# A change to a kernel

A Trainium2 kernel in raw Bass. Each change is traced through the code before it is run; then its result is given, and at the end why.

## The inputs

From the reference program:

~~~python
D_MODEL = 2048
BATCH = 1
SEQ = 256
DEPTH = 1
MEM_LEN = 256
RWKV_HEADS = 16
RWKV_HEAD_DIM = 64
RWKV_WIDTH = RWKV_HEADS * RWKV_HEAD_DIM
ATT_Q_HEADS = 16
ATT_KV_HEADS = 4
ATT_HEAD_DIM = 64
ATT_WIDTH = ATT_Q_HEADS * ATT_HEAD_DIM
ATT_KV_WIDTH = ATT_KV_HEADS * ATT_HEAD_DIM
MIX_WIDTH = RWKV_WIDTH + ATT_WIDTH
WINDOW = 128
BLOCK = 128
DECAY_RANK = 96
ICLR_RANK = 96
VRES_RANK = 64
GATE_RANK = 256
GN_EPS = 64e-5
RWKV_COLS = 3 * RWKV_WIDTH + 2 * DECAY_RANK + 2 * ICLR_RANK + GATE_RANK
IN_COLS = RWKV_COLS + ATT_WIDTH + 2 * ATT_KV_WIDTH
N_BUCKETS = 32
MAX_DISTANCE = 128
XATT_HEADS = 4
XATT_HEAD_DIM = 128
XATT_WIDTH = XATT_HEADS * XATT_HEAD_DIM
N_GROUPS = 4
EXPERTS_PER_GROUP = 8
TOP_K = 2
D_EXPERT = 512
EPS = 1e-6
NEG_INF = -1e30
kernel_name = "hymba_rwkv7_swa_hmoe_encoder"
~~~

The reference program's inputs, by name, type and shape:

~~~text
x: float32 [1, 256, 2048]
mem: float32 [1, 256, 2048]
w_in: float32 [1, 2048, 5248]
shift_prev: float32 [1, 3712]
shift_next: float32 [1, 3712]
decay_w0: float32 [1, 2, 1024]
decay_w2: float32 [1, 2, 96, 1024]
iclr_a0: float32 [1, 2, 1024]
iclr_a2: float32 [1, 2, 96, 1024]
gate_w2: float32 [1, 256, 1024]
vres_v0: float32 [0, 1024]
vres_w1: float32 [0, 1024, 64]
vres_w2: float32 [0, 64, 1024]
k_k: float32 [1, 1024]
k_a: float32 [1, 1024]
r_k: float32 [1, 1024]
ln_x_gain: float32 [1, 1024]
ln_x_bias: float32 [1, 1024]
att_sink: float32 [1, 16]
att_out_gain: float32 [1, 1024]
rel_bias_table: float32 [32, 16]
w_out: float32 [1, 2048, 2048]
norm_mix: float32 [1, 2048]
norm_xatt: float32 [1, 2048]
mem_norm: float32 [1, 2048]
xatt_wq: float32 [1, 2048, 512]
xatt_wk: float32 [1, 2048, 512]
xatt_wv: float32 [1, 2048, 512]
xatt_wo: float32 [1, 512, 2048]
norm_moe: float32 [1, 2048]
router_coarse_w: float32 [1, 2048, 4]
router_coarse_b: float32 [1, 4]
router_fine_w: float32 [1, 2048, 32]
router_fine_b: float32 [1, 4, 8]
expert_w_gate: float32 [1, 4, 8, 2048, 512]
expert_w_up: float32 [1, 4, 8, 2048, 512]
expert_w_down: float32 [1, 4, 8, 512, 2048]
final_norm: float32 [2048]
~~~

## The kernel

This version passes the check below. Parts that the changes do not touch are left out, as marked.

~~~python
import math
from contextlib import ExitStack
import numpy as np
import concourse.bass as bass
from concourse import mybir
F32 = mybir.dt.float32
I32 = mybir.dt.int32
ALU = mybir.AluOpType
ACT = mybir.ActivationFunctionType
AX = mybir.AxisListType
ds = bass.ds
P = 128
D, T, TB = 2048, 256, 2
KD = D // P
C = 1024
CT = C // P
# ... lines 17 to 20 left out
BAND = 3 * P
# ... lines 22 to 30 left out
NCST = 1225
# ... lines 32 to 36 left out
def constants():
# ... lines 38 to 61 left out
    return {"cst": c, "bucket": onehot, "band": np.ascontiguousarray(band)}
class Chain:
    def __init__(self, eng, sem):
        self.eng, self.sem, self.base, self.n = eng, sem, 0, 0
    def add(self, ins):
        ins.then_inc(self.sem, 1)
        self.n += 1
    def sync(self):
        self.eng.wait_ge(self.sem, self.base + self.n)
    def link(self, ins):
        self.add(ins)
        self.sync()
    def enter(self, i, per):
        self.before = self.base + self.n
# ... lines 76 to 83 left out
def encoder(nc, a, out):
    with ExitStack() as ctx:
# ... lines 86 to 92 left out
        tokA = sb("tokA", [P, TB, D])
# ... lines 94 to 99 left out
        cst = sb("cst_sb", [P, NCST])
# ... lines 101 to 106 left out
        ident = cst[:, ID:ID + P]
        tokB = sw[:].rearrange("p z c t -> p z (c t)")
        ringf = ring[:].rearrange("p s n -> p (s n)")
        tokAf = tokA[:].rearrange("p b d -> p (b d)")
# ... lines 111 to 113 left out
        def slot_d(s):
            return ring[:, s, :].rearrange("p (k n) -> p k n", n=D)
        lw = rkvf[:, 0:3 * C].rearrange("p (j c) -> p j c", j=3)
# ... lines 117 to 126 left out
        bias = late[:, 0:4 * BAND].rearrange("p (i e j) -> p i e j", i=2, e=2)
# ... lines 128 to 173 left out
        M_S1, M_S2 = (rest[:, 24 * T + C * n:24 * T + C * n + C].rearrange("p (k t) -> p k t", t=P) for n in range(2))
# ... lines 175 to 180 left out
        wr = cst[:, BO:BO + KD * NR].rearrange("p (k n) -> p k n", k=KD)
        rb = cst[:, BO + 576:BO + 576 + NR]
        gain_moe = cst[:, BO + 612:BO + 612 + KD]
# ... lines 184 to 196 left out
        sqp = st[:, 40:48]
# ... lines 198 to 201 left out
        def fin_part(b, h, n):
            o = D // 2 * n + F * h
            return tokA[:, b, o:o + F]
        idle = gg[:, 0:2, :].rearrange("p c t -> p (c t)")
        wrel = nc.dram_tensor("wrel", (AH, 512), F32)
        h_dram = nc.dram_tensor("h_dram", (T, D), F32)
# ... lines 208 to 213 left out
        RC = 3 * C
        RA = RC + 640
        stream = [(w_in[:, :, RC:RC + 384], 384), (w_in[:, :, RC + 384:RC + 640], 256), (w_in[:, :, RA + C:RA + C + F], F)]
# ... lines 217 to 220 left out
        stream += [(a["xatt_wo"].rearrange("(k p) n -> p k n", p=P), D)]
# ... lines 222 to 230 left out
        names = """x_in0 x_in1 first_std first_hn part0 part1 part2 cst_in par_in par_in_pool lora_in rel_in wrel_out bias_in0 bias_in1 x2_in mem_in gain_in route_in
        gathered h_out landed_b up_rest dn_lo dn_hi out_done zeroed prm_tr prm_ok dve_chain dve_chain2 act_chain
        sq_done ln_done std_done rw_nrm rw_vare rw_std hn_done hn_tr hn_ev_a hn_ev_v tile_mm tile_ev tile_sh lora_act
# ... lines 234 to 238 left out
        m_gate m_sil m_up m_hg m_tr m_xe m_htr m_hT m_dn m_ya m_yv r_oht r_ohtok r_vals r_pick fin_a row_sum comb added w_part gate_rest fin_o pool_step""".split()
        S = {n: sem(n) for n in names}
# ... lines 241 to 261 left out
            return home[:, F * (k - k0):F * (k - k0) + F]
        def in_k(p):
            return PLACE[p % 4].rearrange("p (k n) -> p k n", n=F)
# ... lines 265 to 271 stand in the diff
            def by(v, n):
                return v.rearrange("(r n) -> r n", n=n)
            todo = [(0, r, by(a[name], P)) for r, name in ((P_MIX, "norm_mix"), (P_XATT, "norm_xatt"), (P_MEM, "mem_norm"), (P_MOE, "norm_moe"))]
# ... lines 275 to 282 left out
                dst = plow[r:r + 1] if i == 2 else praw[r:r + src.shape[0], i, 0:src.shape[1]]
                eng.dma_start(dst, src).then_inc(S[done], 16)
        @block.sync
# ... lines 286 to 292 stand in the diff
                src, w = stream[n]
                dst = slot_d(s) if w == D else slot_k(s, w)
# ... lines 295 to 300 stand in the diff
                    sp.wait_ge(S["prm_tr"], 1)
                if n == 12:
                    sp.wait_ge(S["rw_yp"], CT)
# ... lines 304 to 309 left out
                elif n == 0:
                    for q in range(4):
                        k = slice(4 * q, 4 * q + 4)
# ... lines 313 to 327 left out
            def gate_up_halves(p, name, e):
                for h, done in ((0, HALF_SEM[p % 4]), (1, PLACE_SEM[p % 4])):
                    c = slice(SLOT // 2 * h, SLOT // 2 * h + SLOT // 2)
                    sp.dma_start(PLACE[p % 4][:, c], columns(name, e)[:, c]).then_inc(done, 16)
            def down_columns(p, e):
                v = a["wd"][e].rearrange("(h p c) n -> p h c n", h=2, p=P)
                for n, done in ((0, HALF_SEM[p % 4]), (1, PLACE_SEM[p % 4])):
                    c = slice(D // 2 * n, D // 2 * n + D // 2)
                    for h in range(2):
                        sp.dma_start(in_d(p)[:, 2 * h:2 * h + 2, c], v[:, h, :, c]).then_inc(done, 16)
            def quad(q, j0, begins=False, ends=False):
# ... lines 339 to 351 left out
                if ends:
                    sp.wait_ge(S["m_gate"], j0 + 5)
                    sp.dma_start(gain_fin, bass.AP(tensor=a["final_norm"].tensor, offset=0, ap=[[0, P], [1, D]])).then_inc(S["gain_in"], 16)
# ... lines 355 to 363 left out
            for q in range(4):
# ... lines 365 to 367 left out
                if q == 3:
                    sp.wait_ge(S["xs_tr"], XH)
                    put_ahead(2)
                    for b in range(TB):
                        sp.wait_ge(S["r_rows"], 7 + b)
                        sp.dma_start(hv[:, b], tokB[:, b]).then_inc(S["h_out"], 16)
# ... lines 374 to 389 left out
            for k in range(4):
# ... lines 391 to 394 left out
                c = slice(4 * F * k, 4 * F * k + 4 * F)
                sp.dma_start(PLACE[1][:, c], columns("wg", 2)[:, c]).then_inc(S["gate_rest"] if k < 3 else PLACE_SEM[1], 16)
            for n in range(2):
                c = slice(D // 2 * n, D // 2 * n + D // 2)
                src = a["wu"][2].rearrange("(p k r) n -> p k (r n)", p=P, r=D // F)
# ... lines 400 to 403 left out
            for n in range(2):
                c = slice(D // 2 * n, D // 2 * n + D // 2)
                src = a["wg"][3].rearrange("(p k r) n -> p k (r n)", p=P, r=D // F)
# ... lines 407 to 422 left out
            for b in range(TB):
                for n, done in ((0, "fin_a"), (1, "fin_o")):
                    q = slice(D // 2 * n, D // 2 * n + D // 2)
                    sp.wait_ge(S[done], 2 * b + 2)
                    sp.dma_start(ov[:, b, q], tokA[:, b, q]).then_inc(S["out_done"], 16)
            sp.wait_ge(S["out_done"], 16 * 4)
        @block.gpsimd
        def _(pool):
# ... lines 431 to 438 left out
            pool.wait_ge(S["hn_done"], 1)
# ... lines 440 to 447 left out
            for jq in range(8):
# ... lines 449 to 451 left out
                pool.dma_start(bias[:, jq % 2], toep).then_inc(S[f"bias_in{jq % 2}"], 16)
# ... lines 453 to 455 left out
            eye = cst[:, IC:IC + CH].unsqueeze(1).broadcast_to([P, 2, CH])
            for n in range(4 * CT):
                pool.wait_ge(S["rw_mask"], n + 1)
                pool.tensor_tensor(PRN[1][:, n % 4, :, 1, :], GB[:, n % 4, :, 0, :], eye, ALU.add).then_inc(S["rw_plus"], 1)
                if n % 4 == 3:
                    for b in range(TB):
# ... lines 462 to 476 left out
            pool.dma_start(tokA[:], a["x"].rearrange("(b p) d -> p b d", p=P)).then_inc(S["x2_in"], 16)
# ... lines 478 to 484 left out
            for n in range(8):
                q, b = n // 2, n % 2
                pool.wait_ge(S["xw_add"], n + 1)
                pool.tensor_copy(tokB[:, b, :].rearrange("p (k q) -> p k q", k=KD)[:, :, 32 * q:32 * q + 32],
                                 tokA[:, b, F * q:F * q + F].rearrange("p (q k) -> p k q", k=KD)).then_inc(S["r_rows"], 1)
            pool.wait_ge(S["r_mm"], 1)
            pool.memset(xg, 0.0).then_inc(S["zeroed"], 1)
            pool.wait_ge(S["zeroed"], 5)
            pool.wait_ge(S["h_out"], 16 * TB)
            def gather():
                pool.indirect_dma_start(xg, None, h_dram.ap(), bass.IndirectOffsetOnAxis(sidx[:, 0:1], 0),
                                        bounds_check=T - 1, oob_is_err=False).then_inc(S["gathered"], 16)
            pool.wait_ge(S["r_cnt"], 1)
            pool.wait_ge(S["m_tr"], 1)
# ... lines 499 to 519 left out
        def stat(n, k):
            return st[:, n * 6 + 2 * k:n * 6 + 2 * k + 2]
        NORMS = [(tokA, tokB, tokB, hnT, P_MIX), (memtok, memjunk, memtok, memT, P_MEM),
                 (tokA, tokB, tokB, hnT, P_XATT)]
        S_BANK = (4, 0)
        KEYS_AT = (16, 17, 22, 23)
        WO_BANK, TR_BANK = (0, 1, 2, 3, 4, 5, 0, 1), (0, 1, 2, 3, 4, 5, 2, 3)
        @block.scalar
# ... lines 528 to 534 stand in the diff
            log_and_exp()
            eps = dprm[:, 38:39]
            def squares(n, ready, value):
                src, junk = NORMS[n][0], NORMS[n][1]
                act.wait_ge(ready, value)
                for b in range(TB):
                    if n == 1 and b == 1:
                        act.wait_ge(S["sq_done"], 3)
                    A(junk[:, 0 if n == 1 else b, :], src[:, b, :], ACT.Square, accum_out=stat(n, 0)[:, b:b + 1]).then_inc(S["sq_done"], 1)
            def std(n, turn_, ready, value, width=D):
                act.wait_ge(S[ready], value)
                A(stat(n, 2), stat(n, 0), ACT.Ln, scale=1.0 / width, bias=eps).then_inc(S["ln_done"], 1)
                act.wait_ge(S["ln_done"], 2 + turn_)
                A(stat(n, 2), stat(n, 2), ACT.Exp, scale=-0.5).then_inc(S["std_done"], 1)
            def turned(n):
                dst, g = NORMS[n][3], NORMS[n][4]
                for k in range(2, KD, 4):
                    act.wait_ge(S["hn_tr"], KD // 2 * n + k // 2 + 1)
                    for c in (k, k + 1):
                        src = ps[:, k // 2, T * (c % 2):T * (c % 2) + T]
# ... lines 555 to 566 stand in the diff
                act.wait_ge(S["tile_mm"], m + 1)
                if n >= 2:
                    act.wait_ge(S["tile_sh"], n - 1)
                A(raw[0:rows_, n % 2, 1:T + 1], ps[0:rows_, m % 2, 0:T], ACT.Copy).then_inc(S["tile_ev"], 1)
            def lora_out(c):
                act.wait_ge(S["lora_mm"], c + 1)
                for z in range(2):
                    A(sw[:, z, c, :], ps[:, 2 + z, 0:T], ACT.Sigmoid, bias=prm[:, P_W0 + 8 * z + c:P_W0 + 8 * z + c + 1])
                    A(aa[:, z, c, :], ps[:, 4 + z, 0:T], ACT.Sigmoid, bias=prm[:, P_A0 + 8 * z + c:P_A0 + 8 * z + c + 1])
                A(gg[:, c, :], ps[:, 6, 0:T], ACT.Copy).then_inc(S["lora_ev"], 1)
# ... lines 577 to 583 left out
            for m in range(6, 18):
                act.wait_ge(S["tile_mm"], m)
                src = ps[:, (m - 1) % 2, 0:T]
                if m < 8:
                    A(kx[0:64, m - 6, 0, :], src[0:64], ACT.Copy)
                    A(kx[64:128, m - 6, 1, :], src[64:128], ACT.Copy).then_inc(S["tile_ev"], 1)
                elif m < 10:
                    A(vtok[:, m - 8, :], src, ACT.Copy).then_inc(S["tile_ev"], 1)
                else:
                    A(qT[:, m - 10, :], src, ACT.Copy).then_inc(S["tile_ev"], 1)
# ... lines 594 to 597 left out
            def pt_out(i):
# ... lines 599 to 601 left out
                A(probT[:, i % 2].rearrange("p e b q -> p (e b q)"), ps[:, 6 + i % 2, :], ACT.Copy).then_inc(S["pt_ev"], 1)
            def exp_scores(i):
                jq, qb = i // 2, i % 2
                act.wait_ge(S["sc_max"], i + 1)
                for e in range(2):
                    h = 8 * (jq // 4) + jq % 4 + 4 * e
                    ins = A(prob[:, i % 2, e, :], prob[:, i % 2, e, :], ACT.Exp, bias=negm[:, qb, h:h + 1],
                            accum_out=den[:, qb, h:h + 1])
                ins.then_inc(S["pr_done"], 1)
            gam = exps[:, 0:8]
            def exponential(p, n, now=False):
# ... lines 613 to 618 left out
                if n in (3, 7):
                    q = slice(0, 3) if n == 3 else slice(5, 8)
                    A(gam[:, q], exps[:, 16:19] if n == 3 else exps[:, 28:31], ACT.Exp, scale=-C0).then_inc(S["rw_exp"], 1)
                elif n < 8:
                    to, of, sign = ((E_R0, Q0, -1), (E_B0, Q0, 1), (E_A0, QA, -1), None, (E_R1, Q1, -1), (E_B1, Q1, 1), (E_A1, CS1, 1))[n]
                    A(ew[:, to], ew[:, of], ACT.Exp, scale=sign * C0)
            def key_norm(p):
                act.wait_ge(S["rw_n2e"], p + 1)
                A(ew[:, SQ], ew[:, SQ], ACT.Ln).then_inc(S["rw_nrm"], 1)
                act.wait_ge(S["rw_nrm"], 2 * p + 1)
                A(ew[:, SQ], ew[:, SQ], ACT.Exp, scale=-0.5).then_inc(S["rw_nrm"], 1)
            def head_std(p):
                act.wait_ge(S["rw_vare"], p + 1)
                A(VAR, VAR, ACT.Ln).then_inc(S["rw_std"], 1)
                act.wait_ge(S["rw_std"], 2 * p + 1)
                A(VAR, VAR, ACT.Exp, scale=-0.5).then_inc(S["rw_std"], 1)
            for j in range(24):
# ... lines 636 to 640 left out
                if j == 17:
                    act.wait_ge(S["sc_sum"], 17)
                    A(skt, skt, ACT.Exp).then_inc(S["ya_sq"], 1)
                if j == 18:
                    act.wait_ge(S["ya_done"], 18)
                    for b in range(TB):
                        A(yajunk[:, b, :], ya[:, b, :], ACT.Square, accum_out=stat(4, 0)[:, b:b + 1]).then_inc(S["ya_sq"], 1)
                if j == 20:
                    for n in range(8):
                        exponential(0, n, now=True)
                    std(4, 1, "ya_sq", 3, C)
                if j == 21:
                    key_norm(0)
            for c in range(CT):
                act.wait_ge(S["ya_tr"], c // 2 * 2 + 2)
                A(yaT[:, c, :], ps[:, 2 + c // 2, T * (c % 2):T * (c % 2) + T], ACT.Copy,
                  scale=prm[:, P_AG + c:P_AG + c + 1]).then_inc(S["ya_ev"], 1)
            def pair_(p, first, last, next_):
# ... lines 659 to 662 left out
                for g in range(4):
                    act.wait_ge(S["rw_x0"], 4 * p + g + 1)
                    A(XB[:, g], ps[:, 2 * g:2 * g + 2, 0:P], ACT.Copy)
                    A(NB[:, g, 0:P], ps[:, 2 * g, P:T], ACT.Copy).then_inc(S["rw_x0ev"], 1)
                for n in range(24):
# ... lines 668 to 673 left out
                    k = (slice(0, 3, 2), slice(0, 3), slice(0, 3), slice(0, 3), slice(1, 3), slice(1, 2))[l]
                    got = ps[:, 2 * g:2 * g + 2, 0:3 * CH].rearrange("p e (k n) -> p e k n", k=3)
                    ins = A(PRN[(l + 1) % 2][:, g, :, k], got[:, :, k], ACT.Copy)
                    if n in KEYS_AT:
                        ins = A(NB[:, g, P:F - P], ps[:, 2 * g, T:F], ACT.Copy)
# ... lines 679 to 681 left out
                for g in range(4):
                    act.wait_ge(S["rw_xf"], 4 * p + g + 1)
                    A(X[:, g].rearrange("p m e n -> p e m n"), ps[:, 2 * g:2 * g + 2, 0:P].rearrange("p e (m n) -> p e m n", m=2),
                      ACT.Copy).then_inc(S["rw_xe"], 1)
                for i in range(3):
                    for z in range(2):
                        act.wait_ge(S["rw_s"], 6 * p + 2 * i + z + 1)
                        A(SS[:, z, i % 2, :], ps[:, S_BANK[i % 2] + 2 * z, T:T + CH], ACT.Copy).then_inc(S["rw_se"], 1)
# ... lines 690 to 699 left out
            std(1, 2, "sq_done", 4)
            for r in range(KD // 2):
                act.wait_ge(S["hn_tr"], KD // 2 + r + 1)
                for c in (2 * r, 2 * r + 1):
                    src = ps[:, 0, T * (c % 2):T * (c % 2) + T]
                    ins = A(memT[:, c, :], src, ACT.Copy, scale=prm[:, P_MEM + c:P_MEM + c + 1])
                ins.then_inc(S["hn_ev_a"], 1)
            squares(2, S["op_add"], W_ADDS)
            std(2, 3, "sq_done", 6)
            for n in range(2):
                act.wait_ge(S["xk_mm"], n + 1)
                A(kxT[:, 2 * n:2 * n + 2, :].rearrange("p f t -> p (f t)"), ps[:, 0, :], ACT.Copy).then_inc(S["xk_ev"], 1)
            turned(2)
            def queries(f):
                act.wait_ge(S["xk_mm"], 3 + f)
                A(qxT[:, f, :], ps[:, f % 2, 0:T], ACT.Copy).then_inc(S["xk_ev"], 1)
            def exp_head(h):
                act.wait_ge(S["xs_max"], h + 1)
                for b in range(TB):
                    k = 2 * h + b
                    A(xp[:, h, b, :], ps[:, 2 + h % 2, T * b:T * b + T], ACT.Exp, bias=exps[:, 8 + k:9 + k], scale=XD ** -0.5,
                      accum_out=exps[:, 16 + k:17 + k]).then_inc(S["xs_exp"], 1)
            def head_turned(h):
                act.wait_ge(S["xs_tr"], h + 1)
                A(xpT[:, h].rearrange("p b t -> p (b t)"), ps[:, 4 + h % 2, :], ACT.Copy).then_inc(S["xs_trev"], 1)
            def head_out(h):
                act.wait_ge(S["xo_mm"], h + 1)
                A(oT[:, h, :], ps[:, 6 + h % 2, 0:T], ACT.Copy).then_inc(S["xo_ev"], 1)
# ... lines 728 to 739 left out
            def row_squares(n):
                q, b = n // 2, n % 2
                act.wait_ge(S["xw_add"], n + 1)
                act.wait_ge(S["sq_done"], 6 + n)
                A(row_junk, tokA[:, b, F * q:F * q + F], ACT.Square, accum_out=sqp[:, 4 * b + q:4 * b + q + 1]).then_inc(S["sq_done"], 1)
            def rows_turned(n, c0=0):
# ... lines 746 to 748 left out
                A(hnT[:, k:k + 4 - c0, P * b:P * b + P], src, ACT.Copy).then_inc(S["r_ev"], 1)
# ... lines 750 to 753 left out
                rows_turned(n - 2)
            rows_turned(5)
            rows_turned(6)
            row_squares(7)
            rows_turned(7, 2)
            std(3, 4, "row_sum", 1)
            for n in ("m_sil", "m_ya", "r_ohtok"):
                act.sem_inc(S[n], 1)
            act.wait_ge(S["r_m"], 1)
            ac.link(A(rt[:, 100:108].rearrange("p (b n) -> p b n", b=2), rt[:, 100:108].rearrange("p (b n) -> p b n", b=2), ACT.Exp))
            A(rt[:, 108:110], rt[:, 108:110], ACT.Exp).then_inc(S["r_oh"], 1)
            act.wait_ge(S["r_cntv"], 1)
            blocks = act.value_load(nblk[0:1, 0:1], min_val=1, max_val=T // CAP)
            with act.Fori(0, blocks) as b:
                def square(k, n, t, h):
                    o = 4 * t + 2 * n + h
                    return A(rows_junk[:, k % 4, :], fin_part(t, h, n), ACT.Square, accum_out=sqp[:, o:o + 1])
                def table(d):
                    duo = b * (NE // 2) + d
                    act.wait_ge(S["r_tab"], duo + 1)
                    for e in range(2):
                        for h in range(2):
                            ins = A(tab[CAP * h:CAP * h + CAP, ds(2 * d + e, 1)].rearrange("p o v -> p (o v)"),
                                    ps[CAP * e:CAP * e + CAP, 6, 3 * e:3 * e + 3], ACT.Copy)
                    ins.then_inc(S["r_tabok"], 1)
                def turned_rows(j, duo):
                    act.wait_ge(S["r_oht"], duo + 1)
                    act.wait_ge(S["comb"], 4 * j + 4)
                    for e in range(2):
                        for h in range(2):
                            ins = A(OHT[CAP * h:CAP * h + CAP, e], ps[CAP * e:CAP * e + CAP, 7, 0:T], ACT.Copy)
                    ins.then_inc(S["r_ohtok"], 1)
                def job(d, i, first=False, last=False):
# ... lines 787 to 797 left out
                    A(sil, ps[:, 0, 0:T], ACT.Silu, scale=tab[:, ds(e, 1), 2]).then_inc(S["m_sil"], 1)
                    act.wait_ge(S["comb"], 4 * j + 2)
                    act.wait_ge(S["m_dn"], 2 * j + 2)
                    A(ysb[:, 0:F], ps[:, 4, :], ACT.Copy).then_inc(S["m_ya"], 1)
                    if last:
# ... lines 803 to 808 left out
                        A(ysb[:, F:2 * F], ps[:, 5, :], ACT.Copy).then_inc(S["m_yv"], 1)
# ... lines 810 to 814 left out
                    job(d, 0)
                    job(d, 1)
                job(NE // 2 - 1, 0)
                job(NE // 2 - 1, 1, last=True)
            def last_std(t):
                one = slice(t, t + 1)
                act.wait_ge(S["row_sum"], t + 2)
                A(stat(5, 2)[:, one], stat(5, 0)[:, one], ACT.Ln, scale=1.0 / D, bias=eps).then_inc(S["ln_done"], 1)
                act.wait_ge(S["ln_done"], 7 + t)
                A(stat(5, 2)[:, one], stat(5, 2)[:, one], ACT.Exp, scale=-0.5).then_inc(S["std_done"], 1)
            for i, (n, t, h) in enumerate(FIN):
                if i < 4:
                    continue
                act.wait_ge(S["added"], blocks * (8 * NE) + (i + 1))
                square(i, n, t, h).then_inc(S["sq_done"], 1)
                if i == 6:
                    last_std(0)
            def scaled(t, h):
                A(fin_part(t, h, 0), gained[:, t, F * h:F * h + F], ACT.Copy, scale=stat(5, 2)[:, t:t + 1]).then_inc(S["fin_a"], 1)
# ... lines 834 to 841 left out
        def _(dve):
# ... lines 843 to 845 left out
            def normed(n):
                src, _, dst, _, _ = NORMS[n]
                dve.wait_ge(S["std_done"], n + 1)
                for b in range(TB):
                    ins = V.tensor_scalar(dst[:, b, :], src[:, b, :], stat(n, 2)[:, b:b + 1], None, ALU.mult)
                    if b == 0:
                        dc.add(ins)
                    else:
                        ins.then_inc(S["hn_done"], 1)
# ... lines 855 to 861 left out
                        ins = V.tensor_scalar(dst[:, c, :], src, prm[:, g + c:g + c + 1], None, ALU.mult)
                    ins.then_inc(S["hn_ev_v"], 1)
# ... lines 864 to 870 stand in the diff
            low = ps[:, 7, 208:214].rearrange("p (j i) -> p i j", i=2)
            dc.add(V.tensor_copy(prm[:, P_SP + 24:P_SP + 27], low[:, 0, :]))
# ... lines 873 to 876 left out
            dc.link(V.tensor_tensor(dprm[:, 0:30], prm[:, P_SP:P_SP + 30], prm[:, P_SN:P_SN + 30], ALU.add))
            dc.link(V.tensor_scalar(dprm[:, 0:30], dprm[:, 0:30], -1.0, 1.0, ALU.mult, ALU.add))
            dc.link(V.tensor_scalar(dprm[:, 30:38], prm[:, P_KA:P_KA + 8], -1.0, 1.0, ALU.mult, ALU.add))
            def shift(m, n, dst, col, rows_, scratch):
                dve.wait_ge(S["tile_ev"], m + 1)
                r, o = raw[0:rows_, n % 2], scratch[0:rows_, n % 2]
                dc.link(V.tensor_scalar(o, r[:, 1:T + 1], dprm[0:rows_, col:col + 1], None, ALU.mult))
                dc.link(V.scalar_tensor_tensor(o, r[:, 0:T], prm[0:rows_, P_SP + col:P_SP + col + 1], o, ALU.mult, ALU.add))
                V.scalar_tensor_tensor(dst, r[:, 2:T + 2], prm[0:rows_, P_SN + col:P_SN + col + 1], o, ALU.mult, ALU.add).then_inc(S["tile_sh"], 1)
            dve.wait_ge(S["hn_done"], 1)
# ... lines 887 to 896 left out
            def biased(i):
                jq, qb = i // 2, i % 2
                h = 8 * (jq // 4) + jq % 4
                hs = slice(h, h + 5, 4)
# ... lines 901 to 907 left out
                keys = slice(last, last - T if last >= T else None, -1)
                V.scalar_tensor_tensor(pr, ps[:, 4 + i % 2, :].rearrange("p (e j) -> p e j", e=2), 0.125,
                                       bias[:, jq % 2, :, keys], ALU.mult, ALU.add).then_inc(S["sc_sum"], 1)
                dve.wait_ge(S["sc_sum"], i + 1)
                dc.link(V.tensor_reduce(negm[:, qb, hs], pr, AX.X, ALU.max))
                dc.link(V.tensor_tensor(negm[:, qb, hs], negm[:, qb, hs], sinkb[:, hs], ALU.max))
# ... lines 914 to 928 left out
            dc.link(V.tensor_tensor(den, den, skt, ALU.add))
            dc.link(V.reciprocal(den, den))
            dve.wait_ge(S["ya_done"], 16)
            for b in range(TB):
# ... lines 933 to 940 left out
            def halves(f):
                for e in range(2):
                    f(e, slice(CH * e, CH * e + CH))
            def keys(p):
                dc.link(V.tensor_scalar(ew[:, KKR], tile_of(rkv, p + 8), of(P_KK, p), None, ALU.mult))
                V.tensor_tensor(ew[:, SQ], ew[:, KKR], ew[:, KKR], ALU.mult).then_inc(S["rw_sq"], 1)
            def sums(p, z):
                dc.add(V.tensor_tensor_scan(ew[:, CS0 + z], cst[:, SM:SM + T], tile_of(sw[:, z], p), 0.0, ALU.mult, ALU.add))
# ... lines 949 to 971 left out
            def bonus_terms(p):
                dc.sync()
                dc.link(V.tensor_tensor(ew[:, BON], ew[:, KD0], ew[:, KD1], ALU.add))
# ... lines 975 to 990 left out
            def products_bk(p, z, signal=True):
                eb = E_B0 if z == 0 else E_B1
                dc.add(V.tensor_tensor(BT[:, z, :], ew[:, KKR], ew[:, eb], ALU.mult))
                dc.link(V.tensor_tensor(KT[:, z, :], ew[:, KD0 + z], ew[:, eb], ALU.mult))
# ... lines 995 to 997 left out
                else:
                    dc.link(ins)
# ... lines 1000 to 1005 left out
            def deviation(p, src):
                dve.wait_ge(S["rw_yp"], p + 1)
                dc.link(V.scalar_tensor_tensor(DEV, src, -1.0 / 64, Yp, ALU.mult, ALU.add))
# ... lines 1009 to 1013 left out
            def normed_head(p):
                dc.sync()
                dc.link(V.tensor_tensor(DEV, DEV, VAR, ALU.mult))
                dc.add(V.tensor_scalar(DEV, DEV, of(P_LG, p), of(P_LB, p), ALU.mult, ALU.add))
            def gated(p):
                dc.sync()
                dc.link(V.tensor_tensor(DEV, DEV, BNS, ALU.add))
# ... lines 1021 to 1028 left out
            def mask(p, g):
                z = g // 2
                mk = cst[:, MK + P * z:MK + P * z + P].unsqueeze(1).unsqueeze(1).broadcast_to([P, 2, 2, P])
# ... lines 1032 to 1034 left out
            def w_t1(n, k=slice(0, CT)):
# ... lines 1036 to 1115 left out
            for b in range(TB):
                V.tensor_scalar(ya[:, b, :], ya[:, b, :], stat(4, 2)[:, b:b + 1], None, ALU.mult).then_inc(S["ya_hn"], 1)
# ... lines 1118 to 1223 left out
            def memory_block(n, rows_):
                lo, hi = slice(0, T), slice(T, 2 * T)
# ... lines 1226 to 1248 left out
            for h in range(XH):
                dve.wait_ge(S["xs_mm"], h + 1)
                m_ = exps[:, 8 + 2 * h:10 + 2 * h]
                dc.link(V.tensor_reduce(m_, ps[:, 2 + h % 2, :].rearrange("p (b m) -> p b m", b=2), AX.X, ALU.max))
# ... lines 1253 to 1255 left out
                dc.link(V.reciprocal(dn, dn))
                for b in range(TB):
# ... lines 1258 to 1263 left out
            def row_rstd():
                dve.wait_ge(S["sq_done"], 14)
                V.tensor_reduce(stat(3, 0), sqp.rearrange("p (b q) -> p b q", b=2), AX.X, ALU.add).then_inc(S["row_sum"], 1)
                dve.wait_ge(S["std_done"], 4)
            def logits(b):
                dve.wait_ge(S["r_mm"], b + 1)
                dc.add(V.scalar_tensor_tensor(lg[:, b], ps[:, 6 + b, 0:NR], stat(3, 2)[:, b:b + 1], rb, ALU.mult, ALU.add))
# ... lines 1271 to 1273 left out
            for n in range(8):
                b, q = n % 2, slice(F * (n // 2), F * (n // 2) + F)
                dve.wait_ge(S["xw_mm"], n + 1)
                V.tensor_tensor(tokA[:, b, q], tokA[:, b, q], ps[:, WO_BANK[n], :], ALU.add).then_inc(S["xw_add"], 1)
# ... lines 1278 to 1286 left out
            before_ = cst[:, LT:LT + 64].rearrange("p (x y) -> p x y", x=8)
            def ranks(x, n, pairs, out_):
# ... lines 1289 to 1293 left out
                for b in range(TB):
                    dc.add(V.tensor_tensor(pairs[:, b, :, n:2 * n], pairs[:, b, :, n:2 * n], before_[:, 0:n, 0:n], ALU.mult))
                dc.sync()
                dc.link(V.tensor_reduce(out_, pairs, AX.X, ALU.add))
# ... lines 1298 to 1302 left out
            dc.link(V.tensor_scalar(goh, rank[:, :, 0:NG], 0.0, None, ALU.is_equal))
            t4 = t32.rearrange("p b (g x) -> p b g x", g=NG)
            for b in range(TB):
                dc.add(V.tensor_tensor(t4[:, b], fl[:, b], goh[:, b].unsqueeze(2).broadcast_to([P, NG, EPG]), ALU.mult))
            dc.sync()
            dc.link(V.tensor_reduce(fs, t32.rearrange("p b (g x) -> p b x g", g=NG), AX.X, ALU.add))
# ... lines 1309 to 1311 left out
            dc.link(V.tensor_scalar(both, rank, 2.0, None, ALU.is_lt))
            MM = rs(452, NE)
            for b in range(TB):
# ... lines 1315 to 1331 left out
            dc.link(V.tensor_reduce(f2, two, AX.X, ALU.add))
# ... lines 1333 to 1338 left out
            dc.link(V.tensor_tensor(pos, ps[:, 1, 0:2 * NE].rearrange("p (b n) -> p b n", b=2), free, ALU.add))
            def one_hot(t, d):
                pb = pos[:, t, ds(2 * d, 2)].unsqueeze(2).broadcast_to([P, 2, CAP])
                iota = cst[:, IO:IO + CAP].unsqueeze(1).broadcast_to([P, 2, CAP])
# ... lines 1343 to 1346 left out
            dc.link(V.tensor_reduce(cnt[:, 4:5], ps[:, 3, 0:NE], AX.X, ALU.max))
            dc.link(V.tensor_tensor(cnt[:, 0:4], cnt[:, 4:5].broadcast_to([P, 4]), cst[:, TH:TH + 4], ALU.is_gt))
            dc.link(V.tensor_reduce(cnt[:, 5:6], cnt[:, 0:4], AX.X, ALU.add))
# ... lines 1350 to 1360 left out
            dc.link(V.tensor_tensor(w1, w1, pg, ALU.mult))
            dc.link(V.reciprocal(w1, w1))
            dc.link(V.tensor_tensor(w1, w1, stat(3, 2).unsqueeze(2), ALU.mult))
            dc.link(V.tensor_tensor(w2, w1, ex, ALU.mult))
            M1, M2 = rs(260, NE), rs(324, NE)
            for b in range(TB):
# ... lines 1367 to 1371 left out
            for b in range(TB):
                dc.add(V.tensor_copy(vals[:, b, :, 0], cst[:, TV + b:TV + b + 1].broadcast_to([P, NE])))
                dc.add(V.tensor_scalar(t32[:, b], M2[:, b], w2[:, b], None, ALU.mult))
                dc.add(V.tensor_copy(vals[:, b, :, 2], stat(3, 2)[:, b:b + 1].broadcast_to([P, NE])))
            dc.sync()
            for b in range(TB):
# ... lines 1378 to 1390 left out
            with dve.Fori(0, blocks) as b:
# ... lines 1392 to 1397 left out
                def job(d, i, first=False, last=False):
# ... lines 1399 to 1421 left out
                    if last:
                        dc.link(V.tensor_scalar(pos, pos, -float(CAP), None, ALU.add))
                        one_hot(0, 0)
                        one_hot(1, 0).then_inc(S["r_ohv"], 1)
                        add_rows(j, 0, LAST_BANK)
                        add_rows(j, 1, LAST_BANK)
                        dve.wait_ge(S["gain_in"], 16 * b + 16)
                        dve.wait_ge(S["added"], 8 * j + 12)
                        for t in range(TB):
                            for h in range(2):
                                V.tensor_tensor(gained[:, t, F * h:F * h + F], fin_part(t, h, 0), gain_fin[:, F * h:F * h + F], ALU.mult)
                    if last:
# ... lines 1434 to 1452 left out
            def last_sum(t, squares):
                dve.wait_ge(S["sq_done"], squares)
                V.tensor_reduce(stat(5, 0)[:, t:t + 1], sqp[:, 4 * t:4 * t + 4], AX.X, ALU.add).then_inc(S["row_sum"], 1)
            def scaled(t, h):
                V.scalar_tensor_tensor(fin_part(t, h, 1), fin_part(t, h, 1), stat(5, 2)[:, t:t + 1],
                                       gain_fin[:, D // 2 + F * h:D // 2 + F * h + F], ALU.mult, ALU.mult).then_inc(S["fin_o"], 1)
# ... lines 1459 to 1467 left out
        def _(pe):
            mm = nc.tensor.matmul
            tr = nc.tensor.transpose
            pe.wait_ge(S["zeroed"], 2)
            for _ in range(TINY):
                mm(ps[0:32, 6, 0:1], idle[:, 0:32], idle[:, 0:1], start=True, stop=True)
            pe.wait_ge(S["x_in0"], 16)
            for _ in range(WARM_START):
                mm(ps[:, 6, 0:T], idle[:, 0:P], idle[:, T:2 * T], start=True, stop=True)
            def turn(n):
                src = NORMS[n][2]
                for k in range(KD):
                    for b in range(TB):
# ... lines 1481 to 1486 left out
            def first_turn(b, k):
                o = T * (k % 2) + P * b
                return tr(ps[:, k // 2, o:o + P], tokB[:, b, P * k:P * k + P], ident)
            pe.wait_ge(S["cst_in"], 16)
            pe.wait_ge(S["first_hn"], 1)
# ... lines 1492 to 1497 left out
            for j in range(3):
                ins = tr(ps[:, 7, 208 + 2 * j:210 + 2 * j], plow[:, j:j + 4 * DR - 2:3], ident[0:2, 0:2])
# ... lines 1500 to 1505 stand in the diff
            pe.wait_ge(S["prm_ok"], 2)
            for k in (KD - 2, KD - 1):
                for b in range(TB):
# ... lines 1509 to 1526 left out
                return lambda *x: n if x[0] == 0 else view[:, x[1], o:o + (n - 1) * step + 1:step]
            def leave(s, m):
                pe.wait_ge(S["tile_mm"], m)
                pe.sem_inc(used[s], 1)
            def lora_up(c):
                if c == 0:
                    pe.wait_ge(S["lora_in"], 48)
                    pe.wait_ge(S["lora_act"], 2)
                    pe.wait_ge(S["rel_ok"], 1)
                if c >= 1:
                    pe.wait_ge(S["lora_ev"], c)
                q = slice(P * c, P * c + P)
                for j in range(3):
                    for g in range(4):
                        r = slice(32 * g, 32 * g + 32)
                        mm(ps[:, 2 + g, 0:T], lw[r, j, q], lact[r, j, :], start=j == 0, stop=j == 2)
                for k in range(2):
# ... lines 1544 to 1549 stand in the diff
            for m in range(3, 5):
                tile(m, cols(1, 256, P * (m - 3), P))
# ... lines 1552 to 1555 left out
            for b in range(TB):
# ... lines 1557 to 1579 left out
            def turn_p(i):
# ... lines 1581 to 1583 left out
                for e in range(2):
                    for b in range(TB):
# ... lines 1586 to 1588 left out
            def values(i):
# ... lines 1590 to 1593 left out
                for e in range(2):
                    for b in range(TB):
# ... lines 1596 to 1598 left out
            ones2 = cst[:, BO:BO + P]
# ... lines 1600 to 1622 left out
            for c in range(CT):
                for b in range(TB):
# ... lines 1625 to 1639 left out
            def half_of(c):
                return slice(CH * c, CH * c + CH)
            def pair_(p, first, last):
                pe.wait_ge(S["rw_prep"], p + 1)
                for g in range(4):
# ... lines 1645 to 1655 left out
                    for i, keys_ in enumerate((BT, KT)):
                        for c in range(2):
                            t = slice(P * b + CH * c, P * b + CH * c + CH)
# ... lines 1659 to 1842 left out
            def memory_turn(r):
                if r == 0:
                    pe.wait_ge(S["hn_done"], 2)
# ... lines 1846 to 1878 left out
            def keys_turned(n):
                for f in (2 * n, 2 * n + 1):
                    for b in range(TB):
# ... lines 1882 to 1901 left out
            pe.wait_ge(S["hn_done"], 3)
# ... lines 1903 to 1905 left out
            def scored(h):
# ... lines 1907 to 1909 left out
                for b in range(TB):
                    ins = mm(ps[:, 2 + h % 2, T * b:T * b + T], qxT[:, h, P * b:P * b + P], kxT[:, h, :], start=True, stop=True)
                ins.then_inc(S["xs_mm"], 1)
            def head_turn(h):
# ... lines 1914 to 1916 left out
                for m in range(TB):
                    for b in range(TB):
# ... lines 1919 to 1921 left out
            def valued(h):
# ... lines 1923 to 1925 left out
                for m in range(TB):
# ... lines 1927 to 1945 left out
            def attended(n, heads=range(XH)):
                b, q = n % 2, slice(F * (n // 2), F * (n // 2) + F)
# ... lines 1948 to 1953 left out
            def row_turn(n):
# ... lines 1955 to 1960 left out
                for i in range(4):
                    o = F * (n // 2) + P * i
                    bank = TR_BANK[n] + (n == 7 and i >= 2)
                    ins = tr(ps[:, bank, P * i:P * i + P], tokA[:, b, o:o + P], ident)
# ... lines 1965 to 2008 left out
            su, on = cst[:, SU:SU + P], cst[:, ON:ON + P]
            def stay_warm(n):
                for _ in range(WARM_ROUTE[n]):
                    mm(ps[:, 5, 0:T], ident, cst[:, ID:ID + T], start=True, stop=True)
# ... lines 2013 to 2046 left out
            def combine(i, q, banks):
                n, t = q // 2, q % 2
                for h in range(2):
                    rows_ = slice(CAP * h, CAP * h + CAP)
                    ins = mm(ps[:, banks[q][h], :], OHT[rows_, i, P * t:P * t + P], ysb[rows_, F * n:F * n + F], start=True, stop=True)
                ins.then_inc(S["comb"], 1)
            def pick(duo):
                pe.wait_ge(S["r_ohv"], duo + 1)
                pe.wait_ge(S["r_ohtok"], duo + 1)
                for t in range(TB):
                    ins = mm(ps[:, 7, 0:1], OH[:, t].rearrange("p e c -> p (e c)"), cst[:, TV + t:TV + t + 1], start=t == 0, stop=t == 1)
                ins.then_inc(S["r_pick"], 1)
            def table(d):
                for t in range(TB):
# ... lines 2061 to 2070 left out
            with pe.Fori(0, blocks) as b:
                def job(quad, r, first=False, last=False):
# ... lines 2073 to 2081 left out
                        if ends_quad and p + 1 >= LAST_DOWN[p % 4]:
                            n = n + 1
                        pe.wait_ge(PLACE_SEM[p % 4], PLACE_BASE[p % 4] + 16 * n)
# ... lines 2085 to 2091 stand in the diff
                    if begins and r in (1, 2):
                        pe.wait_ge(S["gate_rest"], 48 * r)
                    if begins and r == 3:
# ... lines 2095 to 2138 left out
                    if i == 0:
                        pe.wait_ge(S["r_cnt"], duo + 1)
                        for t in range(TB):
# ... lines 2142 to 2162 left out
                    for n in range(2):
# ... lines 2164 to 2169 left out
                        for k in range(4):
# ... lines 2171 to 2175 left out
                            for h in range(2):
                                o = D // 2 * n + F * h
# ... lines 2178 to 2201 left out
def kernel(**inputs):
# ... lines 2203 to 2212 left out
    for n, w in (("wg", (NE, D, F)), ("wu", (NE, D, F)), ("wd", (NE, F, D)), ("bf", (NE,))):
# ... lines 2214 to 2218 left out
    out = nc.dram_tensor("out", (T, D), F32, kind="ExternalOutput").ap()
    encoder(nc, aps, out)
    r = run(nc, [{f"in_{n}": v for n, v in arrays.items()}], core_ids=[0])
    return r.results[0]["out"].reshape(1, T, D)
~~~

## The check

Each version is built for the chip and then run in the instruction-level simulator with its race detector on. The run must end, and the outputs must be finite and agree with the reference within bounds. A version can fail by a data race, a semaphore race, a deadlock, NaN or inf, wrong values, a read of memory that it has not written, or a refusal by the build. The simulator fills memory that was never written with NaN and refuses most reads of bytes that still belong to an earlier tile. The race detector takes semaphore waits and drains, with what follows from them, as order. Queue order serves between TensorE's matmuls and transposes, except in the row-tile case below; on another engine it does not order a compute instruction's write after an earlier compute instruction's read, whatever the distance. It also counts as data races, when nothing orders them, two engines on one PSUM bank and 32-partition quadrant, reads included; two matmuls from different row tiles of one tiling mode into one bank and quadrant; and two Pool instructions in which different Q7 cores both read or both write the same 16 partitions, the cores being counted from each operand's start partition. A wait on an engine's compute instruction covers its earlier compute instructions. Most reads of SBUF or PSUM bytes last written under another tensor's name are refused, padding included.

## Change 1, to the kernel above

~~~diff
--- before.py
+++ after.py
@@ -265,7 +265,7 @@
         def in_d(p):
             return PLACE[p % 4].rearrange("p (k n) -> p k n", n=D)
         HALF_SEM = (S["x_in0"], S["x_in1"], S["part1"], S["part2"])
-        HALF_BASE = 16
+        HALF_BASE = (32, 32, 16, 16)
         LAST_DOWN = (5, 2, 11, 8)
         block = ctx.enter_context(nc.Block())
         def rows(eng, part, done="par_in"):
@@ -286,7 +286,9 @@
         def _(sp):
             xv = a["x"].rearrange("(b p) d -> p b d", p=P)
             for b in range(TB):
-                sp.dma_start(tokA[:, b], xv[:, b]).then_inc(S[f"x_in{b}"], 16)
+                for h in range(2):
+                    c = slice(C * h, C * h + C)
+                    sp.dma_start(tokA[:, b, c], xv[:, b, c]).then_inc(S[f"x_in{b}"], 16)
             rows(sp, 1)
             for n in range(19):
                 s = where[n]
@@ -295,6 +297,7 @@
                 if uses[n] > 1:
                     sp.wait_ge(used[s], uses[n] - 1)
                 if n == 2:
+                    sp.dma_start(cst[:, P:NCST], a["cst"][:, P:NCST]).then_inc(S["cst_in"], 16)
                     for q, name in ((0, "decay_w2"), (64, "iclr_a2")):
                         sp.dma_start(lw[q:q + 64], a[name].rearrange("z (i j) c -> (z i) j c", j=3)).then_inc(S["lora_in"], 16)
                     sp.dma_start(gw2, a["gate_w2"].rearrange("(k p) c -> p k c", p=P)).then_inc(S["lora_in"], 16)
@@ -528,7 +531,7 @@
         def _(act):
             ac = Chain(act, S["act_chain"])
             A = nc.scalar.activation
-            act.dma_start(cst[:], a["cst"]).then_inc(S["cst_in"], 16)
+            act.dma_start(cst[:, 0:P], a["cst"][:, 0:P]).then_inc(S["cst_in"], 16)
             rows(act, 0)
             def log_and_exp():
                 nc.scalar.add_instruction(mybir.InstLoadActFuncSet(name=nc.get_next_instruction_name(), act_func_set_id=LOG_EXP_SET))
@@ -555,12 +558,19 @@
                         ins = A(dst[:, c, :], src, ACT.Copy, scale=prm[:, g + c:g + c + 1])
                     ins.then_inc(S["hn_ev_a"], 1)
             for b in range(TB):
+                one = slice(b, b + 1)
                 act.wait_ge(S[f"x_in{b}"], 16)
-                A(tokB[:, b, :], tokA[:, b, :], ACT.Square, accum_out=stat(0, 0)[:, b:b + 1]).then_inc(S["sq_done"], 1)
+                ac.link(A(tokB[:, b, 0:C], tokA[:, b, 0:C], ACT.Square, accum_out=stat(0, 0)[:, one]))
+                ac.add(A(stat(0, 1)[:, one], stat(0, 0)[:, one], ACT.Identity, scale=1.0 / D, bias=eps))
+                act.wait_ge(S[f"x_in{b}"], 32)
+                A(tokB[:, b, C:D], tokA[:, b, C:D], ACT.Square, accum_out=sqp[:, one]).then_inc(S["sq_done"], 1)
+                ac.sync()
                 act.wait_ge(S["sq_done"], b + 1)
-                A(stat(0, 2)[:, b:b + 1], stat(0, 0)[:, b:b + 1], ACT.Ln, scale=1.0 / D, bias=eps).then_inc(S["ln_done"], 1)
+                A(stat(0, 2)[:, one], sqp[:, one], ACT.Ln, scale=1.0 / D, bias=stat(0, 1)[:, one]).then_inc(S["ln_done"], 1)
                 act.wait_ge(S["ln_done"], b + 1)
-                A(stat(0, 2)[:, b:b + 1], stat(0, 2)[:, b:b + 1], ACT.Exp, scale=-0.5).then_inc(S["first_std"], 1)
+                A(stat(0, 2)[:, one], stat(0, 2)[:, one], ACT.Exp, scale=-0.5).then_inc(S["first_std"], 1)
+            act.wait_ge(S["first_std"], 2)
+            A(tokB[:, 1, C:D], tokA[:, 1, C:D], ACT.Copy, scale=stat(0, 2)[:, 1:2]).then_inc(S["first_hn"], 1)
             act.wait_ge(S["prm_ok"], 1)
             turned(0)
             def tile_raw(m, n, rows_):
@@ -864,7 +874,8 @@
             for b in range(TB):
                 one = slice(b, b + 1)
                 dve.wait_ge(S["first_std"], b + 1)
-                V.tensor_scalar(tokB[:, b, :], tokA[:, b, :], stat(0, 2)[:, one], None, ALU.mult).then_inc(S[("first_hn", "hn_done")[b]], 1)
+                c = slice(0, C if b else D)
+                V.tensor_scalar(tokB[:, b, c], tokA[:, b, c], stat(0, 2)[:, one], None, ALU.mult).then_inc(S[("first_hn", "hn_done")[b]], 1)
             dve.wait_ge(S["prm_tr"], 1)
             V.tensor_copy(prm[:, 0:208], ps[:, 7, 0:208]).then_inc(S["prm_ok"], 1)
             dve.wait_ge(S["prm_ok"], 1)
@@ -1500,6 +1511,8 @@
             ins.then_inc(S["prm_tr"], 1)
             pe.wait_ge(S["hn_done"], 1)
             for k in range(KD - 2):
+                if k == CT:
+                    pe.wait_ge(S["first_hn"], 2)
                 ins = first_turn(1, k)
                 if k % 2:
                     ins.then_inc(S["hn_tr"], 1)
@@ -1544,6 +1557,8 @@
                     ins = mm(ps[:, 6, 0:T], gw2[:, k, q], lact[:, 3 + k, :], start=k == 0, stop=k == 1)
                 ins.then_inc(S["lora_mm"], 1)
             for m in range(3):
+                if m == 2:
+                    pe.wait_ge(S["cst_in"], 32)
                 tile(m, cols(0, 384, m, P, 3))
             leave(0, 3)
             landing(1)
@@ -2085,7 +2100,7 @@
                     def half_in(p):
                         if ends_quad:
                             n = 4 * b + ((p + 1) // 4 + 1) + (p + 1 >= LAST_DOWN[p % 4])
-                            pe.wait_ge(HALF_SEM[p % 4], HALF_BASE + 16 * n)
+                            pe.wait_ge(HALF_SEM[p % 4], HALF_BASE[p % 4] + 16 * n)
                         else:
                             weights_in(p)
                     half_in(gate)
~~~

### Trace

1. The hunks, in order.
 - `HALF_BASE` becomes `(32, 32, 16, 16)`, indexed beside `HALF_SEM = (x_in0, x_in1, part1, part2)`.
 - SP loads each `tokA[:, b]` as two 1024-column DMAs, each adding 16 to `x_in{b}`.
 - SP at `n == 2` loads `cst[:, P:NCST]` and adds 16 to `cst_in`.
 - ACT loads only `cst[:, 0:P]`, also adding 16 to `cst_in`.
 - ACT squares in halves, using `stat(0,0)`, `stat(0,1)` and `sqp`, then scales `tokB[:, 1, C:D]` and increments `first_hn`.
 - DVE scales `tokB[:, 1]` only over 0:C.
 - PE waits `first_hn >= 2` at `k == CT`.
 - PE waits `cst_in >= 32` before tile 2.
 - PE's `half_in` uses the indexed base.

2. `HALF_BASE`. `x_in0` and `x_in1` now reach 2·16 = 32 from the input loads, while `part1` and `part2` keep 16. At b = 0 the wait is 32 + 16n for places 0 and 1, and 16 + 16n for places 2 and 3. The added 16 matches the one additional DMA on each input semaphore. In PE's preamble, `pe.wait_ge(S["x_in0"], 16)` precedes only matmuls on `idle`, so it guards no `tokA` read. The count closes.

3. Input halves. Does `act.wait_ge(S[f"x_in{b}"], 16)` prove that columns 0:1024 have landed? For b = 0, SP issues h = 0 and then h = 1 with no wait between. Both spread over DMA engines and both add to `x_in0`. The Trainium skill's page "DMA: Bandwidth & Descriptors" says that a DMA's 16 is made of separate engine completions, and that with two DMAs in flight on one semaphore a later one's completions can fill the count before the earlier has landed. For example, 10 increments from h = 0 and 6 from h = 1 make 16 while some of `tokA[:, 0, 0:C]` is still missing. ACT then reads exactly that range in the first Square. The same holds for b = 1. The wait at 32 is sound, but it comes after that read. This is a wait that different increments can meet.

4. Split `cst`. Which increments can meet PE's `pe.wait_ge(S["cst_in"], 16)`? ACT's DMA of columns 0:128 gives 16, and SP's DMA of columns 128:1225 gives another 16. SP's is issued at the start of the `n == 2` branch, before its `prm_tr` wait, which would have followed PE's transposes. The printed `used[s]` wait applies only if the slot was used before. The slot table and some issue lines for n = 0 and 1 are left out, so an unseen order cannot be excluded, but no printed line orders SP's DMA after ACT's landing. If SP's lands first, the wait passes while `ident` is unwritten. As printed, this is a second ambiguous wait.

5. Could the wait at 32 before tile 2 deadlock? `leave(0, 3)` comes after tile 2. A cycle would follow if stream item 2 reused slot 0. `where` and `uses` are left out, so no cycle is asserted. With separate slots SP reaches item 2 and issues both its `cst` load and the lora loads. Later DVE readers of the scan mask and router constants stand behind tile and lora results, hence behind PE's 32.

6. The first ACT statistics at b = 0 and b = 1. The first Square writes `stat(0,0)`, and `ac.link` waits for it. Identity computes sum/D + eps into `stat(0,1)`. The second Square writes `sqp[:, b]`, column 40 + b, outside the `stat` columns 0:36. `ac.sync()` covers Identity and `sq_done >= b + 1` covers the second Square. Ln therefore receives scale·second sum + first mean + eps, which is the original arithmetic. The bias is a legal [P,1] fp32 SBUF operand, and source and bias are both written. `sq_done` still gains two and `ln_done` two. The values close.

7. Overwriting junk in `tokB`. DVE scales `tokB[:, 1, 0:C]` after `first_std >= 2`, whose ACT predecessors include both Squares. ACT scales columns C:D after `first_std >= 2`, and the earlier `sq_done >= 2` wait covers the Square into those bytes. The written halves are disjoint and both read `tokA`. PE's k = 0..7 reads columns 0:1023 after `hn_done >= 1`; k = 8..13 begins at column 1024 after `first_hn >= 2`. The data partition itself is right.

8. Whose increment meets `pe.wait_ge(S["first_hn"], 1)`? DVE at b = 0 increments on finishing `tokB[:, 0, :]`. ACT now increments the same semaphore after scaling batch 1's upper half. ACT waits for `first_std` to be 2, and both of those increments are ACT's own; it does not wait for DVE's first normalization. One admissible schedule has `first_std = 1`, DVE still running on batch 0, ACT completing batch 1's statistics and its copy, and `first_hn = 1` from ACT. PE would then transpose batch 0 while DVE writes it. Timing may make that unlikely, since ACT has several instructions to finish, but no semaphore orders DVE's increment before ACT's. The later wait at 2 is safe since it needs both. The wait at 1 is ambiguous independently of any DMA ordering model and of any hidden line in SP's loop.

9. Remaining chain counts. `ac.link`, `ac.add` and `ac.sync` advance `act_chain` by two per batch through the same Chain object, so its later targets follow. Identity, Copy, Square, Ln and Exp are legal ACT operations; the Trainium skill lists cheap functions as present in every set. No shape or space growth appears.

10. Ranking. Step 8 is the firmest fault: two engines increment `first_hn` without mutual order while PE waits for one. Step 3 is met earlier in the program, with shared DMA completions, and step 4 adds cross-queue ambiguity on `cst_in`. Each also permits a premature read, but the root is an ambiguous semaphore wait. The forecast is a semaphore race, with a reported data race as the main alternative.

Verdict before the run: it fails with a semaphore race (chance of passing: 6 in 100).

### Result

The version failed with a semaphore race.

~~~text
SemaphoreRace: PE (I-4126) waits for semaphore $106 x_in0 >= 16, which can be met by SP (I-52) (incremented it to 16) and also by SP (I-53) (incremented it to 32): on hardware the wait may pass after either.
~~~

## Trying a fix

The message names PE's preamble wait `pe.wait_ge(S["x_in0"], 16)`, which step 2 cleared because it guards no read. Both SP half loads of batch 0 add 16 to `x_in0`: I-52 reaches 16, I-53 reaches 32, and nothing orders them. The change's inner `for h` loop set it off. ACT's waits at 16 share the fault, and steps 4 and 8 hold for `cst_in` and `first_hn`. Each upper half can take a count of its own: `gain_in` and `out_done` are otherwise incremented only late in the printed code. On the other two, the second increment can be ordered after the first. Also, `hn_done` no longer covers ACT's half, so Pool and DVE, which wait on it, need `first_hn` at 2.

~~~diff
--- before.py
+++ after.py
@@ -266,5 +266,5 @@
             return PLACE[p % 4].rearrange("p (k n) -> p k n", n=D)
         HALF_SEM = (S["x_in0"], S["x_in1"], S["part1"], S["part2"])
-        HALF_BASE = (32, 32, 16, 16)
+        HALF_BASE = (16, 16, 16, 16)
         LAST_DOWN = (5, 2, 11, 8)
         block = ctx.enter_context(nc.Block())
@@ -289,5 +289,6 @@
                 for h in range(2):
                     c = slice(C * h, C * h + C)
-                    sp.dma_start(tokA[:, b, c], xv[:, b, c]).then_inc(S[f"x_in{b}"], 16)
+                    done = (f"x_in{b}", ("gain_in", "out_done")[b])[h]
+                    sp.dma_start(tokA[:, b, c], xv[:, b, c]).then_inc(S[done], 16)
             rows(sp, 1)
             for n in range(19):
@@ -298,4 +299,5 @@
                     sp.wait_ge(used[s], uses[n] - 1)
                 if n == 2:
+                    sp.wait_ge(S["cst_in"], 16)
                     sp.dma_start(cst[:, P:NCST], a["cst"][:, P:NCST]).then_inc(S["cst_in"], 16)
                     for q, name in ((0, "decay_w2"), (64, "iclr_a2")):
@@ -429,5 +431,5 @@
                     sp.wait_ge(S[done], 2 * b + 2)
                     sp.dma_start(ov[:, b, q], tokA[:, b, q]).then_inc(S["out_done"], 16)
-            sp.wait_ge(S["out_done"], 16 * 4)
+            sp.wait_ge(S["out_done"], 16 * 5)
         @block.gpsimd
         def _(pool):
@@ -441,4 +443,5 @@
             rows(pool, 2, "par_in_pool")
             pool.wait_ge(S["hn_done"], 1)
+            pool.wait_ge(S["first_hn"], 2)
             pool.memset(tokAf[:, 2048:3072], 0.0).then_inc(S["zeroed"], 1)
             pool.wait_ge(used[2], 1)
@@ -563,5 +566,5 @@
                 ac.link(A(tokB[:, b, 0:C], tokA[:, b, 0:C], ACT.Square, accum_out=stat(0, 0)[:, one]))
                 ac.add(A(stat(0, 1)[:, one], stat(0, 0)[:, one], ACT.Identity, scale=1.0 / D, bias=eps))
-                act.wait_ge(S[f"x_in{b}"], 32)
+                act.wait_ge(S[("gain_in", "out_done")[b]], 16)
                 A(tokB[:, b, C:D], tokA[:, b, C:D], ACT.Square, accum_out=sqp[:, one]).then_inc(S["sq_done"], 1)
                 ac.sync()
@@ -571,4 +574,5 @@
                 A(stat(0, 2)[:, one], stat(0, 2)[:, one], ACT.Exp, scale=-0.5).then_inc(S["first_std"], 1)
             act.wait_ge(S["first_std"], 2)
+            act.wait_ge(S["first_hn"], 1)
             A(tokB[:, 1, C:D], tokA[:, 1, C:D], ACT.Copy, scale=stat(0, 2)[:, 1:2]).then_inc(S["first_hn"], 1)
             act.wait_ge(S["prm_ok"], 1)
@@ -896,4 +900,5 @@
                 V.scalar_tensor_tensor(dst, r[:, 2:T + 2], prm[0:rows_, P_SN + col:P_SN + col + 1], o, ALU.mult, ALU.add).then_inc(S["tile_sh"], 1)
             dve.wait_ge(S["hn_done"], 1)
+            dve.wait_ge(S["first_hn"], 2)
             for m in range(5):
                 shift(m, m, lact[:, m, :], 24 + m, P, sht)
@@ -1437,5 +1442,5 @@
                         add_rows(j, 0, LAST_BANK)
                         add_rows(j, 1, LAST_BANK)
-                        dve.wait_ge(S["gain_in"], 16 * b + 16)
+                        dve.wait_ge(S["gain_in"], 16 * b + 32)
                         dve.wait_ge(S["added"], 8 * j + 12)
                         for t in range(TB):
~~~

Each half load now has a count of its own until late increments ordered after ACT's waits. `gain_in` starts one load higher, so DVE waits for 16b + 32; `out_done` closes at five DMAs, 80. The second increments of `cst_in` and `first_hn` follow the first. The new waits form no printed cycle. Left-out waits on `gain_in` or `out_done`, or left-out early readers of upper `cst` columns or `tokB`, are the remaining risk. Chance of passing: 70 in 100.

The patched version passed the check.

The pass shows that the check finds no race in the patched version, which was not run on a chip. It cures the fault and keeps the half loads. SP now waits for ACT's `cst_in` load, and ACT's copy waits for DVE's batch 0, so two overlaps go. The printed lines do not bear out "need `first_hn` at 2". Pool's memset covers `tokA[:, 1, 0:C]`, which ACT's copy does not touch. Each DVE `shift` first waits on `tile_ev`, which in the printed code only ACT increments, after that copy. As printed both waits are surplus order; only left-out lines could need Pool's, and no run tested the patch without them.

## Why change 1 failed

The rule is that an increment outside a wait's count that could stand in for a counted one is safe only if ordered after the wait or after the increments it counts. The Trainium skill's "DMA: Bandwidth & Descriptors" gives the hardware ground. In the starting kernel a single input DMA per batch gave 16 one meaning. PE's wait only releases matmuls on `idle`; ACT's guards its first Square, so a chip could read stale input (not run).

The trace in hindsight. The verdict was right. Step 3 had the rule and the shared semaphore, but on ACT's wait. Step 2 had the reported line in hand and set it aside because it "guards no `tokA` read"; that is true, yet the check objects to this very wait.

Step 10's "Step 8 is the firmest fault" overlooks that the `x_in0` wait is just as ambiguous, and earlier on PE. The message does not test steps 4 and 8. By the printed code step 8 is a real second fault, which the patched version removes by ordering ACT's increment after DVE's. Step 4's doubt rested partly on left-out lines; the patched version removes it by making SP wait before its `cst` load.

To carry over. When a change adds an increment to a semaphore, by splitting a DMA or by letting a second engine signal, check every wait on that semaphore, on every engine, including waits that guard no data and only pace warm-up work. An increment that a wait does not count, but that could stand in for a counted one, must be ordered after that wait or after the increments that it counts.
